# A change to a kernel

A Trainium2 kernel in raw Bass. Each change is traced through the code before it is run; then its result is given, and at the end why.

## The inputs

From the reference program:

~~~python
D_MODEL = 1024
BATCH = 1
SEQ = 256
DEPTH = 2
HEAD_DIM = 64
ROPE_THETA = 500000.0
ROT_DIM = HEAD_DIM // 4
GRID_W = 64
EPS = 1e-6
NEG_INF = -1e30
QBLK = 128
A_HEADS = 3 * D_MODEL // (4 * HEAD_DIM)
A_WIDTH = A_HEADS * HEAD_DIM
A_PATTERNS = ((128, 1), (512, 4), (2048, 16))
B_GROUP_DIM = 64
B_GROUPS = D_MODEL // (4 * B_GROUP_DIM)
B_WIDTH = B_GROUPS * B_GROUP_DIM
B_CHUNK = 128
EVEN_IN = 3 * A_WIDTH + 2 * B_WIDTH
C_HEADS = D_MODEL // (2 * HEAD_DIM)
C_Q_RANK = D_MODEL // 4
C_KV_RANK = D_MODEL // 8
C_NOPE = HEAD_DIM
C_ROPE = HEAD_DIM // 2
C_V = HEAD_DIM
D_HEADS = D_MODEL // (2 * HEAD_DIM)
D_KV_HEADS = 2
D_GROUP = D_HEADS // D_KV_HEADS
D_THETA = 10000.0
ODD_IN = C_Q_RANK + C_KV_RANK + C_ROPE + (D_HEADS + 2 * D_KV_HEADS) * HEAD_DIM
N_EXPERTS = 16
EC_FACTOR = 2
EXPERT_FF = 512
N_Q_HEADS = 8
N_KV_HEADS = 2
GROUP = N_Q_HEADS // N_KV_HEADS
WINDOW = 128
ATTN_BLOCK = WINDOW
Q_WIDTH = N_Q_HEADS * HEAD_DIM
KV_WIDTH = N_KV_HEADS * HEAD_DIM
def setup_inputs(seed=0):
    out = dict(first_inputs(seed))
    for name, value in second_inputs(seed + 1).items():
        if name != "x":
            out[name + "_2"] = value
    return out
def setup_inputs(seed=0):
    import zlib
    import numpy as np
    out = dict(_drawn_inputs(seed))
    spreads = {}
    factors = {'even_gmlp_norm': 2.966,
     'even_b_spatial': 2.881,
     'odd_cq_norm': 8.0,
     'odd_ckv_norm': 8.0,
     'odd_dq_norm': 8.0,
     'odd_dk_norm': 8.0,
     'norm_ffn1_2': 4.677,
     'norm_mix_2': 3.495,
     'norm_ffn2_2': 5.541,
     'attn_sinks_2': 18.126,
     'conv_ln_g_2': 22.343,
     'conv_ln_b_2': 23.126,
     'gate_a_b_2': 51.319,
     'gate_x_b_2': 33.801,
     'norm_final_2': 22.141,
     'conv_b_b_2': 8.0,
     'lru_conv_b_2': 4.944,
     'rel_bias_2': 3.226}
    for name, (base, spread) in spreads.items():
        noise = np.random.default_rng([zlib.crc32(name.encode()), seed]).standard_normal(out[name].shape)
        drawn = base * np.exp(spread * noise) if base else spread * noise
        out[name] = jnp.asarray(drawn.astype(out[name].dtype))
    for name, factor in factors.items():
        out[name] = (out[name] * factor).astype(out[name].dtype)
    return out
~~~

## The kernel

This version passes the check below. Parts that the changes do not touch are left out, as marked.

~~~python
from contextlib import ExitStack
import concourse.bass as bass
import numpy as np
from concourse import mybir
F32 = mybir.dt.float32
F32R = mybir.dt.float32r
ACT = mybir.ActivationFunctionType
ALU = mybir.AluOpType
AX = mybir.AxisListType
P = 128
T = 256
NT = T // P
D = 1024
KD = D // P
SLOT = 4096
RING = 6
EPS, LN_EPS = 1e-6, 1e-5
OFF = -1e30
E, CAP = 16, 32
GRP = P // CAP
# ... lines 21 to 31 left out
HELD = ((2, 0), (2, 1), (2, 2), (3, 0), (3, 1))
AHEAD = len(HELD)
# ... lines 34 to 36 left out
START, N_SLOTS = {}, 0
for _name, _n in STAGES:
    START[_name] = N_SLOTS
# ... lines 40 to 47 left out
    at, out = 0, {}
# ... lines 49 to 55 left out
def build(nc, stream, ahead, params, consts, buckets, final_rows, x_in, out):
    ctx = ExitStack()
    with ctx:
        def sb(name, shape, dt=F32):
            return ctx.enter_context(nc.sbuf_tensor(name, shape, dt))
        def sem(name):
            return ctx.enter_context(nc.semaphore(name))
# ... lines 63 to 78 left out
        bank = [ctx.enter_context(nc.psum_tensor(f"bank{i}", [P, 512], F32)) for i in range(8)]
# ... lines 80 to 84 left out
        ident, flip = cc("ident"), cc("flip")
        gains = pc("gains").rearrange("p (n k) -> p n k", k=KD)
        W = work
# ... lines 88 to 114 left out
        slot_in = [sem(f"slot_in{i}") for i in range(RING)]
        slot_used = [sem(f"slot_used{i}") for i in range(RING)]
# ... lines 117 to 127 left out
        turned = sem("turned")
        turn_out = [sem("turn_out_act"), sem("turn_out_dve")]
# ... lines 130 to 140 left out
        probs_done = sem("probs_done")
        probs_turned = sem("probs_turned")
        probsT_done = sem("probsT_done")
# ... lines 144 to 151 stand in the diff
        hcur_out = [sem("hcur_out_act"), sem("hcur_out_dve")]
        expert_gu = sem("expert_gu")
        expert_silu = sem("expert_silu")
# ... lines 155 to 197 left out
        def loaded(eng, n):
            eng.wait_ge(slot_in[n % RING], 16 * (n // RING + 1))
        def used(eng, n):
            eng.wait_ge(slot_used[n % RING], n // RING + 1)
        def release(ins, n):
            ins.then_inc(slot_used[n % RING], 1)
# ... lines 204 to 217 left out
        route_T = cat[:, :, :].rearrange("p a b -> p (a b)").rearrange("p (k t) -> p k t", k=KD)
# ... lines 219 to 311 left out
        scan_a, scan_b, chosen, placed = (W[0:E, 12544 + T * i:12544 + T * (i + 1)] for i in range(4))
        ones = W[0:E, 13568:13568 + T]
# ... lines 314 to 316 left out
        pick_g = region(14336, (NT, P))
        aff = region(14592, (NT, E))
        posT = region(14624, (NT, E))
        top8 = W[0:E, 14656:14664]
# ... lines 321 to 326 stand in the diff
        TURNS, TURN_AT = [], {}
        for name, groups in (("n0", raw_groups()), ("a", A_GROUPS), ("cat_a", gated_group()), ("n1", route_groups(1)),
                             ("n2", raw_groups()), ("c1", C1_GROUPS), ("c2", C2_GROUPS), ("c3", C3_GROUPS),
# ... lines 330 to 332 left out
            TURN_AT[name] = (len(TURNS), len(TURNS) + len(groups))
            TURNS += groups
        SPLIT_TURNS = ("n0", "cat_a", "n2", "n4", "cat_s", "n6", "n7", "n8", "n9")
        TURN_DONE, totals = [], {}
        for name, (first, end) in TURN_AT.items():
# ... lines 338 to 341 left out
        def turn_pe(pe, name, lo=0, hi=None):
            first, end = TURN_AT[name]
            for g in range(first + lo, end if hi is None else first + hi):
                if g >= 4:
                    pe.wait_ge(*TURN_DONE[g - 4])
                for src, at, rows, cols in TURNS[g][0]:
                    out = bank[g % 4][0:rows, at:at + cols]
                    if name == "s1" and g == end - 1:
                        last = nc.tensor.matmul(out, src, flip, start=True, stop=True)
                    else:
                        last = nc.tensor.transpose(out, src, ident)
                last.then_inc(turned, 1)
        def turn_evac(eng, which, name, lo=0, hi=None):
            first, end = TURN_AT[name]
            for g in range(first + lo, end if hi is None else first + hi):
                if g % 2 != which:
                    continue
                eng.wait_ge(turned, g + 1)
                for dst, (rows, at, n), gain in TURNS[g][1]:
                    src = bank[g % 4][0:rows, at:at + n]
                    if which == 0:
                        last = nc.scalar.activation(dst, src, ACT.Copy, scale=1.0 if gain is None else gain)
                    elif gain is None:
                        last = nc.vector.tensor_copy(dst, src)
                    else:
                        last = nc.vector.tensor_scalar(dst, src, gain, None, ALU.mult)
                last.then_inc(turn_out[which], 1)
# ... lines 369 to 375 left out
        def split_evac(eng, which, name, j):
            g = TURN_AT[name][0] + j - CAT_FROM.get(name, 0)
            if which == 0:
                eng.wait_ge(turned, g + 1)
            else:
                eng.wait_ge(turn_hi, TURN_DONE[g][1])
            left_lo = cat_lo if name.startswith("cat") else norm_lo
            for kk in range(2):
# ... lines 384 to 389 left out
                gain = None if name.startswith("cat") else gains[:, int(name[1:]), k:k + 1]
# ... lines 391 to 397 left out
            last.then_inc(turn_lo if which else turn_hi, 1)
        def turns_out(eng, name):
            first, end = TURN_AT[name]
            for g in range(max(first, end - 2), end):
                eng.wait_ge(*TURN_DONE[g])
# ... lines 403 to 435 left out
        def split_high(act, name, u, it=0):
# ... lines 437 to 439 left out
            elif u % 4 == 0 or (name == "a_in" and u == 3):
                act.wait_ge(slot_in[n % RING], 16 * (n // RING + 1) + 16 * it)
            if u >= depth(name) or name in FOLLOWS_UNITS or name == "r_out":
                act.wait_ge(unit_used, UNIT_BASE[name] + u - depth(name) + 1 + PASS_UNITS * it)
            nc.scalar.activation(high_buf(name, u), raw_unit(name, u), ACT.Copy).then_inc(hi_done, 1)
        def split_low(v, name, u, it=0):
# ... lines 446 to 449 left out
            low.then_inc(slot_used[n % RING] if slot_end(name, u) else lo_done, 1)
        def high_ready(pe, name, u, it=0):
            pe.wait_ge(hi_done, UNIT_BASE[name] + u + 1 + PASS_UNITS * it)
        def low_ready(pe, name, u, it=0):
            n = START[name] + u // 4
            if slot_end(name, u):
                pe.wait_ge(slot_used[n % RING], n // RING + 1 + it)
            else:
                pe.wait_ge(lo_done, LOW_BASE[name] + low_count(name, u) + (PASS_UNITS - RING) * it)
        PROJ, PROJ_AT = [], {}
        SPLIT_PROJ = {"a_in": "n0", "a_out": "cat_a", "c_in": "n2", "c_out": "cat_c", "s_out": "cat_s", "r_out": None}
        TURNED_FROM = {"cat_a": 3, "cat_c": 4, "cat_s": 2}
        def left_ready(pe, name, j):
            turns = SPLIT_PROJ[name]
# ... lines 464 to 469 left out
        def plain(n, width, last=True):
# ... lines 471 to 492 left out
        def split_stage(m):
            for name in SPLIT_PROJ:
                first, end = PROJ_AT[name]
# ... lines 496 to 517 left out
        def split_proj_pe(pe, name, after=None, rows_done=None):
# ... lines 519 to 521 left out
            for m in range(first, end):
# ... lines 523 to 548 left out
                for j in range(4):
# ... lines 550 to 572 left out
                    for kk in range(2):
                        for t in range(NT):
                            mm = nc.tensor.matmul(proj_bank(m, t)[:, 0:width], left_hi[:, 2 * j + kk, t * P:(t + 1) * P],
                                                  low[:, kk, 0:width], start=False, stop=(j == 3 and kk == 1),
                                                  skip_group_check=True)
# ... lines 578 to 580 left out
        def split_proj(eng, which, name, dst=None, midway=None, after=None, among=None, evac=None, factor=None):
            first, end = PROJ_AT[name]
# ... lines 583 to 615 left out
        def proj_copy_one(eng, m, t, dst, scalar=None):
# ... lines 617 to 631 left out
        def proj_copy(eng, name, t, dst):
            first, end = PROJ_AT[name]
# ... lines 634 to 639 left out
        def residual_add(v, name, rows_done=None):
            first, end = PROJ_AT[name]
            for m in range(first, end):
                for t in range(NT):
# ... lines 644 to 654 left out
                    else:
                        add.then_inc(x_ready if m == end - 1 and t == 1 else proj_free[t], 1)
        X_SOURCE = [(x_loaded[1], 16), (x_ready, 1), (scatter_added, 1), (x_ready, 2), (scatter_added, 2), (x_ready, 3),
                    (x_ready, 4), (x_ready, 5), (x_ready, 6), (x_ready, 7), (x_ready, 8), (x_ready, 9)]
        TAILS = ["a_out", "c_out", "ffn0", "s_out", "ffn1", "ffn2", "r_out", "ffn3"]
        PARTS, TAIL_AT, count, tails = {}, {}, 0, 0
        for p, name in ((1, "a_out"), (2, "moe0"), (3, "c_out"), (4, "moe1"), (6, "ffn0"), (7, "s_out"), (8, "ffn1"),
                        (9, "ffn2"), (10, "r_out"), (11, "ffn3")):
            if name.endswith("_out"):
                first, end = PROJ_AT[name]
# ... lines 665 to 677 left out
        PARTS[0] = [(x_loaded[0], 16), (x_loaded[1], 16), (x_loaded[0], 16)]
# ... lines 679 to 686 left out
        SS, MS, RS = 64, 68, 70
        ROWS = [(0, slice(0, 512)), (0, slice(512, 1024)), (1, slice(0, 512)), (1, slice(512, 1024))]
        HALVES = [(0, slice(0, 512)), (1, slice(0, 512)), (0, slice(512, 1024)), (1, slice(512, 1024))]
        ORDER = {6: ROWS, 9: ROWS, 11: ROWS}
# ... lines 691 to 700 left out
        def norm_act(act, p, name):
            scratch, stage = W[:, 13824:14848], STAGE_AFTER.get(name)
            done = SQUARES[p][0]
            for i in range(3):
                t, cols = ORDER[p][i]
                at = SS + 2 * t + cols.start // 512
                act.wait_ge(*PARTS[p][i])
# ... lines 708 to 725 left out
            nc.scalar.activation(xn[:, 0, 0:512], x[:, 0, 0:512], ACT.Copy, scale=stat[:, RS:RS + 1]).then_inc(xn_done[0], 1)
            if late:
                act.wait_ge(*X_SOURCE[p])
                split_high(act, stage, 0)
            act.wait_ge(power_out, POWERS[name + "b"] + 1)
            nc.scalar.activation(xn[:, 1, 512:1024], x[:, 1, 512:1024], ACT.Copy,
                                 scale=stat[:, RS + 1:RS + 2]).then_inc(xn_done[0], 1)
# ... lines 733 to 737 left out
            nc.gpsimd.tensor_tensor(stat[:, dst:dst + w], stat[:, src:src + w], cc("half")[:, 0:w],
                                    ALU.pow).then_inc(power_out, 1)
        def norm_sums(v, p):
            v.wait_ge(*X_SOURCE[p])
# ... lines 742 to 747 left out
        def row_sums(v, p):
            v.wait_ge(*X_SOURCE[p])
# ... lines 750 to 755 left out
        def route_norm_act(act, p, q):
            scratch = W[:, 13824:14848]
            for i in range(3):
                t, cols = HALVES[i]
                act.wait_ge(*PARTS[p][i])
                if i == 2:
# ... lines 762 to 781 stand in the diff
            v.wait_ge(power_out, POWERS[name] + 1)
            nc.vector.tensor_scalar(xn[:, 0, 512:1024], x[:, 0, 512:1024], stat[:, RS:RS + 1], None,
                                    ALU.mult).then_inc(xn_done[1], 1)
# ... lines 785 to 795 left out
        rows, rows_sq = W[:, 0:D], W[:, 2048:2048 + D]
        x_sq = [W[:, 1024:1536], W[:, 1536:2048], W[:, 4096:4608], W[:, 4608:5120]]
        ZX, ZZ, ZM, ZR = 80, 84, 88, 104
        def quarter_ready(eng, p, i):
            eng.wait_ge(*(PARTS[p][i] if i < 3 else X_SOURCE[p]))
        def raw_turn_pe(pe, name, i):
            t = HALVES[i][0]
            quarter_ready(pe, RAW[name], i)
            for j in (2 * (i // 2), 2 * (i // 2) + 1):
# ... lines 805 to 807 left out
                if t == 1:
                    last.then_inc(turned, 1)
# ... lines 810 to 815 left out
        def scale_act(act, name):
            n = 1 + SCALED_HIDDEN.index(name)
            act.wait_ge(scale_turned, n)
            nc.scalar.activation(row_scale, bank[1][:, 0:T], ACT.Copy).then_inc(scale_out, 1)
        def raw_norm_act(act, name):
            p = RAW[name]
            scratch = W[:, 0:1024] if p == 10 else W[:, 13824:14848]
            for i in range(2):
                t, cols = HALVES[i]
# ... lines 825 to 829 left out
        def row_stats_act(act, name):
            p = RAW[name]
            for i in range(2):
                t, cols = HALVES[i]
# ... lines 834 to 836 left out
        def row_stats_dve(v, name):
            p = RAW[name]
            for i in (2, 3):
                t, cols = HALVES[i]
# ... lines 841 to 847 left out
        def c_in_ahead(eng, which):
# ... lines 849 to 851 left out
            for j in range(EARLY):
                split_evac(eng, which, "n2", j)
                if j == 0:
                    eng.wait_ge(*X_SOURCE[2])
                part_of(eng, "c_in", j)
        def raw_norm_dve(v, name, early=0):
# ... lines 858 to 860 left out
            for i in (2, 3):
                t, cols = HALVES[i]
# ... lines 863 to 871 left out
        def double_norm_act(act):
            def square(i):
                t, cols = HALVES[i]
# ... lines 875 to 878 left out
            nc.scalar.activation(rows_sq, rows, ACT.Square).then_inc(rows_squared, 1)
# ... lines 880 to 887 left out
        def double_norm_dve(v):
            def weighted_sum(i):
                cols = HALVES[i][1]
# ... lines 891 to 917 left out
        def norm_pe(pe, q):
            name = f"n{q}"
            first, end = TURN_AT[name]
# ... lines 921 to 942 left out
        HEADS = {
# ... lines 944 to 955 left out
        PAIRS = {name: len(heads) // 2 for name, heads in HEADS.items()}
        PAIR_AT = {"a": 0, "c": PAIRS["a"], "s": PAIRS["a"] + PAIRS["c"]}
# ... lines 958 to 1109 left out
        def rope(v, items, half, signal=None, at=TMP, scratch=W):
# ... lines 1111 to 1193 left out
        def a_mix_pe(pe):
            def after(c, j):
# ... lines 1196 to 1205 left out
                elif c == 4:
                    pe.wait_ge(turn_src, 2)
                    turn_pe(pe, "a")
            split_proj_pe(pe, "a_in", after)
            projected(pe, "a_in")
            turns_out(pe, "a")
# ... lines 1212 to 1218 stand in the diff
        def c_up_dst(t):
            return lambda c: (upq[:, t, 0:512], upq[:, t, 512:768], kc[:, t, :, 0:HD], vC[:, t, :])[c]
        def c_mix_dve(v):
            def latents():
                v.wait_ge(proj_free[0], freed(C_IN, 0))
                v.wait_ge(proj_free[1], freed(C_IN, 1))
                for t in range(NT):
                    for i, cols in enumerate((slice(0, 256), slice(256, 384))):
                        last = nc.vector.tensor_tensor_reduce(xnf[:, 768 + 384 * t + cols.start:768 + 384 * t + cols.stop], uC[:, t, cols],
                                                              uC[:, t, cols], 1.0, 0.0, ALU.mult, ALU.add,
# ... lines 1229 to 1244 left out
            def gained(t, c):
                at, n = (512, 512) if c == 1 else (1024, P)
                v.wait_ge(squared, 2 * (c - 1) + t + 1)
                gain = nc.vector.scalar_tensor_tensor(uC[:, t, at:at + n], proj_bank(C_IN + c, t)[:, 0:n],
                                                      stat[:, RS + t:RS + t + 1], pc("dgain")[:, at - 512:at - 512 + n],
                                                      ALU.mult, ALU.mult)
                return gain.then_inc(heads_out, 1)
# ... lines 1252 to 1338 left out
        def c_mix_pe(pe):
# ... lines 1340 to 1346 left out
            split_proj_pe(pe, "c_in", after)
            projected(pe, "c_up")
            pe.wait_ge(turn_src, 4)
            turn_pe(pe, "c2")
            turns_out(pe, "c2")
            pe.wait_ge(heads_out, 2 * NT)
            def head_turn():
                pe.wait_ge(turn_src, 5)
# ... lines 1355 to 1361 stand in the diff
            back = sum(1 for at in HELD if not first or at < (e, 0))
            n = n0 + 3 * e - back + (0 if first else 3 * GRP)
# ... lines 1364 to 1367 left out
                three.append(None if (e, i) in HELD else n)
                n += 0 if (e, i) in HELD else 1
# ... lines 1370 to 1397 stand in the diff
            mm.then_inc(route_pe, 1)
            pe.wait_ge(route_dve, d + 3)
            for t in range(NT):
# ... lines 1401 to 1407 stand in the diff
                    for gg in range(2):
                        for t in range(NT):
# ... lines 1410 to 1416 stand in the diff
                    na, nb, nd = moe_slots(n0, e, first)
# ... lines 1418 to 1424 stand in the diff
                    def spent(mm, n):
                        if n is None:
                            mm.then_inc(ahead_used, 1)
                        else:
                            release(mm, n)
                    for half, n in enumerate((na, nb)):
                        if e == 0:
                            pe.wait_ge(hcur_out[half], 4 * l + 1 + g)
                        w = weights(half, n).rearrange("p (k m c) -> p k m c", k=4, m=2)
                        for kk in range(4):
                            for j in range(4):
                                mm = nc.tensor.matmul(bank[4 + e % 2][32 * j:32 * j + 32, 0:256],
                                                      hcur[:, 4 * half + kk, e * CAP:(e + 1) * CAP],
                                                      w[:, kk, :, j * P:(j + 1) * P],
                                                      start=(half == 0 and kk == 0), stop=(half == 1 and kk == 3),
                                                      skip_group_check=True)
                        if half == 0:
# ... lines 1442 to 1449 stand in the diff
                        pe.wait_ge(y_out[0], 4 * seen + e)
                        pe.wait_ge(y_out[1], 4 * seen + e)
                    for j in range(4):
                        for i in range(4):
                            mm = nc.tensor.matmul(bank[7][32 * i:32 * i + 32, 0:256],
                                                  actT_e[:, e % 2, j * CAP:(j + 1) * CAP],
                                                  w[:, j, i * 256:(i + 1) * 256], start=(j == 0), stop=(j == 3),
                                                  skip_group_check=True)
# ... lines 1458 to 1460 left out
                    if first and e == 1:
                        others()
# ... lines 1463 to 1468 stand in the diff
                    half, t = divmod(i, 2)
                    mm = nc.tensor.matmul(bank[2 * t + half][:, :], pcur[:, t * P:(t + 1) * P],
                                          ybuf[:, half * 512:(half + 1) * 512], start=first, stop=True,
# ... lines 1472 to 1481 stand in the diff
                last = nc.scalar.activation(hcur[:, k, :], bank[4][:, k * P:(k + 1) * P], ACT.Copy,
                                            scale=gains[:, q, k:k + 1])
            last.then_inc(hcur_out[0], 1)
        def moe_act(act, l, n0):
# ... lines 1486 to 1488 left out
            for t in range(NT):
                last = nc.scalar.activation(aff[:, t, :], route_bank[l][t][:, 0:E], ACT.Exp,
                                            scale=stat[:, RS + t:RS + t + 1], bias=stat[:, 72 + t:73 + t], accum_out=stat[:, 74 + t:75 + t])
            last.then_inc(route_act, 1)
            hcur_act(act, l, q)
            def others():
# ... lines 1495 to 1506 stand in the diff
                        act.wait_ge(ahead_used, AHEAD * l + HELD.index((e, 2)) + 1)
                    else:
                        act.wait_ge(slot_used[nd % RING], nd // RING + 1 + (0 if first else 2 * (g - 1)))
                    for i in range(2):
                        last = nc.scalar.activation(ybuf[32 * e:32 * e + 32, i * 256:(i + 1) * 256],
                                                    bank[7][32 * i:32 * i + 32, 0:256], ACT.Copy)
                    last.then_inc(y_out[0], 1)
                    if first and e == 1:
                        others()
                    if first and e == 2 and l == 1:
# ... lines 1517 to 1525 stand in the diff
                last = nc.vector.tensor_scalar(hcur[:, k, :], bank[5][:, (k - 4) * P:(k - 3) * P], gains[:, q, k:k + 1],
                                               None, ALU.mult)
            last.then_inc(hcur_out[1], 1)
        def moe_dve(v, l, n0):
            q = 1 if l == 0 else 3
            s, a = 5 * l, 2 * l
            v.wait_ge(route_pe, s + 1)
            for t in range(NT):
                last = nc.vector.tensor_reduce(stat[:, 72 + t:73 + t], route_bank[l][t][:, 0:E], AX.X, ALU.max, negate=True)
# ... lines 1535 to 1540 left out
            v.wait_ge(route_pe, s + 2)
            nc.vector.memset(ones, 1.0)
            step(v, nc.vector.tensor_copy(scan_a, rank_bank[l][0][0:E, 0:T]))
            src, dst = scan_a, scan_b
            for _ in range(CAP // 8):
                step(v, nc.vector.max(top8, src))
                step(v, nc.vector.match_replace(dst, top8, src, -1.0))
                src, dst = dst, src
            step(v, nc.vector.tensor_scalar(chosen, src, -1.0, None, ALU.is_equal))
            step(v, nc.vector.tensor_tensor_scan(dst, ones, chosen, 0.0, ALU.mult, ALU.add))
            nc.vector.tensor_tensor(placed, dst, chosen, ALU.mult).then_inc(route_dve, 1)
            v.wait_ge(route_pe, s + 3)
            def picked(places, first, end):
# ... lines 1554 to 1568 left out
            for t in range(NT):
                last = nc.vector.tensor_tensor(pickg[:, t, :].rearrange("p (e c) -> p e c", e=E),
                                               pick[:, t, :].rearrange("p (e c) -> p e c", e=E),
                                               aff[:, t, :].unsqueeze(2).to_broadcast([P, E, CAP]), ALU.mult)
            last.then_inc(route_dve, 1)
            v.wait_ge(route_dve, 6 * l + 5)
            for t in range(NT):
                nc.vector.tensor_scalar(pick[:, t, P:], pick[:, t, P:], stat[:, RS + t:RS + t + 1], None, ALU.mult)
            def others():
# ... lines 1578 to 1584 stand in the diff
                    v.wait_ge(expert_silu, 4 * seen + e + 1)
                    nc.vector.tensor_tensor(act_e[:, e % 2, :], silu_e[:, e % 2, :], bank[4 + e % 2][:, P:2 * P],
# ... lines 1587 to 1592 stand in the diff
                        v.wait_ge(ahead_used, AHEAD * l + HELD.index((e, 2)) + 1)
                    else:
                        v.wait_ge(slot_used[nd % RING], nd // RING + 1 + (0 if first else 2 * (g - 1)))
                    for i in range(2, 4):
                        last = nc.vector.tensor_copy(ybuf[32 * e:32 * e + 32, i * 256:(i + 1) * 256],
                                                     bank[7][32 * i:32 * i + 32, 0:256])
                    last.then_inc(y_out[1], 1)
# ... lines 1600 to 1608 stand in the diff
                    v.wait_ge(scattered, 4 * l + 5)
                else:
                    v.wait_ge(scatter_part, 12 * l + 10 + i)
                xs = x[:, t, cols]
                nc.vector.tensor_tensor(xs, bank[2 * t + cols.start // 512][:, :], xs,
                                        ALU.add).then_inc(scatter_added if i == 3 else x_part, 1)
        def moe_pool(pool, l):
# ... lines 1616 to 1624 stand in the diff
        def hidden_bank(f, which):
            return bank[5 - f % 2 + 2 * which]
        def ffn_pe(pe, i):
            base, name = FT * i, f"ffn{i}"
            turns, first = FFN_TURNS[name], TURN_AT[FFN_TURNS[name]][0]
            def parts(u):
                return (half(name, u).rearrange("p (k c) -> p k c", k=KD) for half in (high_buf, low_buf))
            def hidden(f, u, which, it):
                out = hidden_bank(f, which)[:, 0:T]
# ... lines 1634 to 1642 left out
            def first_hidden():
                units = [(hidden_bank(0, which)[:, 0:T], *parts(u)) for which, u in enumerate((gate_unit(0), up_unit(0)))]
                def by_high(j):
                    pe.wait_ge(turn_hi, TURN_DONE[first + j][1])
# ... lines 1647 to 1650 left out
                def by_low(j):
                    pe.wait_ge(*TURN_DONE[first + j])
# ... lines 1653 to 1688 left out
            def down(f, it=0):
# ... lines 1690 to 1703 left out
                for j in range(4):
                    t, half = j // 2, j % 2
# ... lines 1706 to 1710 left out
                for j in range(4):
                    t, half = j // 2, j % 2
# ... lines 1713 to 2076 left out
        def r_gates_act(act):
# ... lines 2078 to 2095 left out
            nc.scalar.activation(tnh, tnh, ACT.Sqrt, scale=-1.0).then_inc(rec_act, 1)
# ... lines 2097 to 2104 left out
            for j in range(4):
                act.wait_ge(rec_out, j + 1)
                nc.scalar.activation(rec_left[:, 2 * j:2 * j + 2, :], tnh[:, 2 * j:2 * j + 2, :], ACT.Copy).then_inc(rec_hi, 1)
# ... lines 2108 to 2196 left out
        def _(sp):
            first, early = PCOL["gains"][1], CCOL["eps"][1]
            sp.dma_start(con[:, 0:early], consts[:, 0:early]).then_inc(const_in, 16)
            sp.dma_start(par[:, 0:first], params[:, 0:first]).then_inc(const_in, 16)
            for t in range(NT):
                sp.dma_start(x[:, t, :], x_in[t * P:(t + 1) * P, :]).then_inc(x_loaded[t], 16)
# ... lines 2203 to 2205 left out
            for s in range(1, RING):
                if s == 2:
                    sp.dma_start(con[:, early:], consts[:, early:]).then_inc(params_in, 16)
                    sp.dma_start(par[:, first:], params[:, first:]).then_inc(params_in, 16)
                sp.dma_start(ring[:, s, :], stream[s, :, :]).then_inc(slot_in[s], 16)
            def refill(n):
                sp.wait_ge(slot_used[n % RING], n // RING)
                sp.dma_start(ring[:, n % RING, :], stream[n, :, :]).then_inc(slot_in[n % RING], 16)
            def refills(first, end):
                aligned = -(-first // RING) * RING
                for n in range(first, min(aligned, end)):
                    refill(n)
                if aligned // RING < end // RING:
                    with sp.Fori(aligned // RING, end // RING) as r:
                        for s in range(RING):
                            sp.wait_ge(slot_used[s], r)
                            sp.dma_start(ring[:, s, :], stream[bass.ds(r * RING + s, 1), :, :]
# ... lines 2223 to 2234 stand in the diff
                sp.dma_start(kept_slot[:, :], ahead[AHEAD * l + AHEAD - 1, :, :]).then_inc(ahead_in[AHEAD - 1], 16)
# ... lines 2236 to 2246 stand in the diff
                sp.wait_ge(signal, value)
                sp.dma_start(out[t * P:(t + 1) * P, :], x[:, t, :]).then_inc(stored, 16)
            sp.wait_ge(stored, 16 * NT)
        @block.scalar
        def _(act):
            def norm(p, q):
                norm_act(act, p, f"n{q}")
                if f"n{q}" not in SPLIT_TURNS:
                    turn_evac(act, 0, f"n{q}")
# ... lines 2256 to 2309 left out
        def _(pool):
            pool.wait_ge(const_in, 32)
            for name in POWERS:
                src, dst, w = {"gmlp": (80, 104, 8), "latents": (80, 104, 4), "heads_q": (84, 108, 16), "heads_k": (100, 124, 4), "ln": (80, 104, 4), "f0": (ZM, ZR, 4)}\
# ... lines 2314 to 2340 left out
def rope_table(pos, width, theta):
    half = width // 2
# ... lines 2343 to 2358 left out
        "ident": np.eye(P), "flip": np.eye(P)[::-1], "band": tiles(band * 8),
# ... lines 2360 to 2375 left out
def rows(v):
# ... lines 2377 to 2397 left out
def weight_stream(i):
    s = np.zeros((N_SLOTS, P, SLOT), np.float32)
    ahead = np.zeros((2 * AHEAD, P, SLOT), np.float32)
    def put(n, pieces):
        w, at = s[n].reshape(P, KD, 512), 0
# ... lines 2403 to 2467 left out
    stream, ahead = weight_stream(i)
# ... lines 2469 to 2480 left out
~~~

## The check

Each version is built for the chip and then run in the instruction-level simulator with its race detector on. The run must end, and the outputs must be finite and agree with the reference within bounds. A version can fail by a data race, a semaphore race, a deadlock, NaN or inf, wrong values, a read of memory that it has not written, or a refusal by the build. The simulator fills memory that was never written with NaN and refuses most reads of bytes that still belong to an earlier tile.

## Change 1, to the kernel above

~~~diff
--- before.py
+++ after.py
@@ -144,8 +144,9 @@
         heads_done = sem("heads_done")
         norm_done = sem("norm_done")
         cat_hi, cat_low = sem("cat_hi"), sem("cat_low")
+        row_turned, row_out = sem("row_turned"), [sem("row_out_act"), sem("row_out_dve")]
         route_pe, route_act, route_dve = sem("route_pe"), sem("route_act"), sem("route_dve")
-        staged = sem("staged")
+        picked, staged = sem("picked"), sem("staged")
         ahead_in = [sem(f"ahead_in{i}") for i in range(AHEAD)]
         ahead_used = sem("ahead_used")
         gathered = sem("gathered")
@@ -321,6 +322,8 @@
         ahead_buf = [region(0, (SLOT,)), region(SLOT, (SLOT,)),
                      nc.alloc_sbuf_tensor_at("ahead2", [P, SLOT], F32, offset=xn_base),
                      nc.alloc_sbuf_tensor_at("ahead3", [P, SLOT], F32, offset=cat_base), kept_slot]
+        AHEAD_LOADS = (1, 2, 1, 2, 1)
+        EARLY_COLS = 1536
         silu_f = region(2048, (2, T))
         act_f = region(2560, (2, T))
         up_f = region(5120, (2, T))
@@ -762,20 +765,42 @@
                     act.wait_ge(sq_act, SQUARES[p][0] + 1)
                 nc.scalar.activation(scratch[:, 512 * (i % 2):512 * (i % 2) + 512], x[:, t, cols], ACT.Square, scale=D ** -0.5,
                                      accum_out=stat[:, SS + i:SS + i + 1]).then_inc(sq_act, 1)
-                if i:
-                    turn_evac(act, 0, f"n{q}", 2 * i - 2, 2 * i)
+                if i == 1:
+                    turn_evac(act, 0, f"n{q}", 0, 2)
+            for t in range(NT):
+                route_rows_out(act, 0, q, t)
         def route_dve_norm(v, p, q):
+            route_rows_out(v, 1, q, 0)
             norm_sums(v, p)
-            turn_evac(v, 1, f"n{q}", 2, 4)
+            route_rows_out(v, 1, q, 1)
             v.wait_ge(power_out, POWERS[f"n{q}"] + 1)
-        def route_turn_pe(pe, p, q, half):
-            if half == 0:
-                pe.wait_ge(*PARTS[p][0])
-                pe.wait_ge(*PARTS[p][1])
+        def route_turn_pe(pe, p, q):
+            pe.wait_ge(*PARTS[p][0])
+            pe.wait_ge(*PARTS[p][1])
+            turn_pe(pe, f"n{q}", 0, 2)
+        def route_rows_pe(pe, p, q, t):
+            pe.wait_ge(*(X_SOURCE[p] if t else PARTS[p][2]))
+            for j in (2, 3):
+                g = TURN_AT[f"n{q}"][0] + j
+                pe.wait_ge(*TURN_DONE[g - 2 if t else g - 4])
+                for src, at, rows, cols in TURNS[g][0][t::2]:
+                    mm = nc.tensor.transpose(bank[(g - 2 * t) % 4][0:rows, at:at + cols], src, ident)
+                mm.then_inc(turned if t else row_turned, 1)
+        def route_rows_out(eng, which, q, t):
+            l, first = q // 2, TURN_AT[f"n{q}"][0] + 2
+            g = first + (first + which) % 2
+            if t:
+                eng.wait_ge(turned, g + 1)
             else:
-                pe.wait_ge(*PARTS[p][2])
-                pe.wait_ge(*X_SOURCE[p])
-            turn_pe(pe, f"n{q}", 2 * half, 2 * half + 2)
+                eng.wait_ge(row_turned, 2 * l + 1 + g - first)
+            cols = slice(t * P, (t + 1) * P)
+            for dst, (rows, at, n), gain in TURNS[g][1]:
+                bank_cols = bank[(g - 2 * t) % 4][:, at + t * P:at + (t + 1) * P]
+                if which:
+                    last = nc.vector.tensor_scalar(dst[:, cols], bank_cols, gain, None, ALU.mult)
+                else:
+                    last = nc.scalar.activation(dst[:, cols], bank_cols, ACT.Copy, scale=gain)
+            last.then_inc(turn_out[which] if t else row_out[which], 1)
         def norm_dve(v, p, q):
             name, stage = f"n{q}", STAGE_AFTER.get(f"n{q}")
             row_sums(v, p)
@@ -1212,7 +1237,7 @@
             def gated_turn():
                 turn_pe(pe, "cat_a")
             attend_pe(pe, "a", gated_turn)
-            split_proj_pe(pe, "a_out", rows_done=lambda: route_turn_pe(pe, 1, 1, 0))
+            split_proj_pe(pe, "a_out", rows_done=lambda: route_turn_pe(pe, 1, 1))
         ropeC = cc("ropeC").rearrange("p (n t c) -> p n t c", n=2, t=NT)
         ropeD = cc("ropeD").rearrange("p (n t c) -> p n t c", n=2, t=NT)
         C_IN = PROJ_AT["c_in"][0]
@@ -1355,7 +1380,7 @@
                 turn_pe(pe, "c3")
                 turns_out(pe, "c3")
             attend_pe(pe, "c", head_turn)
-            split_proj_pe(pe, "c_out", rows_done=lambda: route_turn_pe(pe, 3, 3, 0))
+            split_proj_pe(pe, "c_out", rows_done=lambda: route_turn_pe(pe, 3, 3))
         router = pc("router").rearrange("p (l k e) -> p l k e", l=2, k=KD)
         iota = cc("iota")
         def moe_slots(n0, e, first):
@@ -1370,28 +1395,34 @@
             return three
         route_bank = [[bank[4 + 2 * t + PROJ_AT[name][0] % 2] for t in range(NT)] for name in ("a_out", "c_out")]
         rank_bank = [[bank[5 + 2 * t - PROJ_AT[name][0] % 2] for t in range(NT)] for name in ("a_out", "c_out")]
-        def gather_pe(pe, chosen_at):
-            for k in range(KD):
+        def gather_pe(pe, half):
+            for k in range(4 * half, 4 * half + 4):
                 for t in range(NT):
-                    mm = nc.tensor.matmul(bank[4 + k // 4][:, (k % 4) * P:(k % 4 + 1) * P], x[:, t, k * P:(k + 1) * P],
-                                          chosen_at(t), start=(t == 0), stop=(t == NT - 1))
-                if k % 4 == 3:
-                    mm.then_inc(gathered, 1)
+                    mm = nc.tensor.matmul(bank[4 + half][:, (k % 4) * P:(k % 4 + 1) * P], x[:, t, k * P:(k + 1) * P],
+                                          pick_g[:, t, :], start=(t == 0), stop=(t == NT - 1))
+            mm.then_inc(gathered, 1)
         def moe_pe(pe, l, n0):
             s, a, d = 5 * l, 2 * l, 6 * l
             p = q = 1 + 2 * l
             turns = TURN_AT[f"n{q}"][0]
-            def logits(ks):
-                for k in ks:
-                    if k % 2 == 0:
+            def logit(k, t):
+                return nc.tensor.matmul(route_bank[l][t][:, 0:E], route_T[:, k, t * P:(t + 1) * P],
+                                        router[:, l, k, :], start=(k == 0), stop=(k == KD - 1), skip_group_check=True)
+            route_rows_pe(pe, p, q, 0)
+            for k in range(4):
+                if k % 2 == 0:
+                    pe.wait_ge(*TURN_DONE[turns + k // 2])
+                for t in range(NT):
+                    logit(k, t)
+            route_rows_pe(pe, p, q, 1)
+            for t in range(NT):
+                for k in range(4, KD):
+                    if t:
                         pe.wait_ge(*TURN_DONE[turns + k // 2])
-                    for t in range(NT):
-                        mm = nc.tensor.matmul(route_bank[l][t][:, 0:E], route_T[:, k, t * P:(t + 1) * P],
-                                              router[:, l, k, :], start=(k == 0), stop=(k == KD - 1))
-                return mm
-            logits(range(4))
-            route_turn_pe(pe, p, q, 1)
-            logits(range(4, 8)).then_inc(route_pe, 1)
+                    else:
+                        pe.wait_ge(row_out[(turns + k // 2) % 2], l + 1)
+                    mm = logit(k, t)
+            mm.then_inc(route_pe, 1)
             pe.wait_ge(route_dve, d + 2)
             for t in range(NT):
                 mm = nc.tensor.transpose(rank_bank[l][0][0:E, t * P:(t + 1) * P], aff[:, t, :], ident)
@@ -1401,7 +1432,8 @@
                 mm = nc.tensor.transpose(rank_bank[l][1][:, t * E:(t + 1) * E], placed[:, t * P:(t + 1) * P], ident[0:E, 0:E])
             mm.then_inc(route_pe, 1)
             pe.wait_ge(route_dve, d + 4)
-            gather_pe(pe, lambda t: pick_g[:, t, :])
+            gather_pe(pe, 0)
+            gather_pe(pe, 1)
             def others():
                 pe.wait_ge(route_dve, d + 5)
                 for b in range(2):
@@ -1410,7 +1442,7 @@
                             mm = nc.tensor.transpose(bank[b][:, gg * T + t * P:gg * T + (t + 1) * P],
                                                      pickg[:, t, (2 * b + gg) * P:(2 * b + gg + 1) * P], ident)
                     mm.then_inc(route_pe, 1)
-            def group(g, first):
+            def group(g, first, final=False):
                 seen = 4 * l + g
                 later = 0 if first else 32 * (g - 1)
                 for e in range(GRP):
@@ -1418,7 +1450,7 @@
                     def weights(i, n):
                         if n is None:
                             b = HELD.index((e, i))
-                            pe.wait_ge(ahead_in[b], 16 * (l + 1))
+                            pe.wait_ge(ahead_in[b], 16 * AHEAD_LOADS[b] * (l + 1))
                             return ahead_buf[b]
                         pe.wait_ge(slot_in[n % RING], 16 * (n // RING + 1) + later)
                         return slot(n)
@@ -1442,8 +1474,14 @@
                             spent(mm, na)
                         else:
                             mm.then_inc(expert_gu, 1)
+                    ahead_gather = e == GRP - 1 and not final
+                    if ahead_gather:
+                        pe.wait_ge(picked, 3 * l + g + 1)
+                        gather_pe(pe, 0)
                     pe.wait_ge(expert_act, 4 * seen + e + 1)
                     nc.tensor.transpose(bank[6][:, 0:P], act_e[:, e % 2, :], ident).then_inc(expert_turned, 1)
+                    if ahead_gather:
+                        gather_pe(pe, 1)
                     pe.wait_ge(expert_actT, 4 * seen + e + 1)
                     w = weights(2, nd).rearrange("p (j c) -> p j c", j=4)
                     if e >= 1:
@@ -1463,6 +1501,8 @@
                 if first:
                     pe.wait_ge(route_act, a + 2)
                     pe.wait_ge(route_dve, d + 6)
+                else:
+                    pe.wait_ge(staged, 3 * l + g)
                 pe.wait_ge(y_out[0], 4 * seen + 4)
                 pe.wait_ge(y_out[1], 4 * seen + 4)
                 for i in range(4):
@@ -1472,10 +1512,9 @@
                                           skip_group_check=True)
                     mm.then_inc(scattered if i == 3 else scatter_part, 1)
             group(0, True)
-            with pe.Fori(1, E // GRP) as g:
-                pe.wait_ge(staged, 3 * l + g)
-                gather_pe(pe, lambda t: pick_g[:, t, :])
+            with pe.Fori(1, E // GRP - 1) as g:
                 group(g, False)
+            group(E // GRP - 1, False, True)
         def hcur_act(act, l, q, g=0):
             act.wait_ge(gathered, 8 * l + 1 + 2 * g)
             for k in range(4):
@@ -1495,12 +1534,14 @@
                 act.wait_ge(route_pe, s + 4)
                 nc.scalar.activation(pcur, bank[0][:, 0:T], ACT.Copy)
                 nc.scalar.activation(putT[:, 1, :], bank[0][:, T:2 * T], ACT.Copy).then_inc(route_act, 1)
-            def group(g, first):
+            def group(g, first, final=False):
                 seen = 4 * l + g
                 for e in range(GRP):
                     nd = moe_slots(n0, e, first)[2]
                     act.wait_ge(expert_gu, 4 * seen + e + 1)
                     nc.scalar.activation(silu_e[:, e % 2, :], bank[4 + e % 2][:, 0:P], ACT.Silu).then_inc(expert_silu, 1)
+                    if e == GRP - 1 and not final:
+                        hcur_act(act, l, q, g + 1)
                     if e == 0:
                         act.wait_ge(scattered, seen + 1)
                     if nd is None:
@@ -1517,9 +1558,9 @@
                         act.dma_start(W[:, 0:D], bass.AP(tensor=final_rows.tensor, offset=0, ap=[[0, P], [1, D]]))\
                            .then_inc(final_in, 16)
             group(0, True)
-            with act.Fori(1, E // GRP) as g:
-                hcur_act(act, l, q, g)
+            with act.Fori(1, E // GRP - 1) as g:
                 group(g, False)
+            group(E // GRP - 1, False, True)
         def hcur_dve(v, l, q, g=0):
             v.wait_ge(gathered, 8 * l + 2 + 2 * g)
             for k in range(4, KD):
@@ -1578,7 +1619,7 @@
                 v.wait_ge(route_pe, s + 5)
                 nc.vector.tensor_copy(putT[:, 2:4, :].rearrange("p a b -> p (a b)"),
                                       bank[1][:, :]).then_inc(route_dve, 1)
-            def group(g, first):
+            def group(g, first, final=False):
                 seen = 4 * l + g
                 for e in range(GRP):
                     nd = moe_slots(n0, e, first)[2]
@@ -1587,6 +1628,8 @@
                                             ALU.mult).then_inc(expert_act, 1)
                     v.wait_ge(expert_turned, 4 * seen + e + 1)
                     nc.vector.tensor_copy(actT_e[:, e % 2, :], bank[6][:, 0:P]).then_inc(expert_actT, 1)
+                    if e == GRP - 1 and not final:
+                        hcur_dve(v, l, q, g + 1)
                     if e == 0:
                         v.wait_ge(scattered, seen + 1)
                     if nd is None:
@@ -1600,9 +1643,9 @@
                     if first and e == 1:
                         others()
             group(0, True)
-            with v.Fori(1, E // GRP) as g:
-                hcur_dve(v, l, q, g)
+            with v.Fori(1, E // GRP - 1) as g:
                 group(g, False)
+            group(E // GRP - 1, False, True)
             for i in range(4):
                 t, cols = HALVES[i]
                 if i == 3:
@@ -1616,9 +1659,11 @@
             pool.wait_ge(route_act, 2 * l + 2)
             pool.wait_ge(route_dve, 6 * l + 6)
             with pool.Fori(1, E // GRP) as g:
+                pool.wait_ge(gathered, 8 * l + 2 * g)
+                for t in range(NT):
+                    copy = nc.gpsimd.tensor_copy(pick_g[:, t, :], W[:, bass.ds(g * P + 8192 + 512 * t, P)])
+                copy.then_inc(picked, 1)
                 pool.wait_ge(scattered, 4 * l + g + 1)
-                for t in range(NT):
-                    nc.gpsimd.tensor_copy(pick_g[:, t, :], W[:, bass.ds(g * P + 8192 + 512 * t, P)])
                 nc.gpsimd.tensor_copy(pcur, W[:, bass.ds(g * T + 10240, T)]).then_inc(staged, 1)
         NEXT_FFN = {"ffn1": "ffn2", "ffn2": "r_in"}
         FFN_TURNS = {"ffn0": "n4", "ffn1": "n6", "ffn2": "n7", "ffn3": "n9"}
@@ -2223,12 +2268,22 @@
                                          .rearrange("a p n -> (a p) n")).then_inc(slot_in[s], 16)
                 for n in range(max(aligned, end // RING * RING), end):
                     refill(n)
+            def ahead_part(l, i, first, end):
+                sp.dma_start(ahead_buf[i][:, first:end], ahead[AHEAD * l + i, :, first:end]).then_inc(ahead_in[i], 16)
+            def load_early(l):
+                name = "c" if l else "a"
+                if l:
+                    sp.wait_ge(ahead_used, AHEAD * l)
+                ahead_part(l, 3, SLOT // 2, SLOT)
+                sp.wait_ge(heads_done, PAIR_AT[name] + PAIRS[name])
+                ahead_part(l, 0, 0, SLOT)
+                ahead_part(l, 1, 0, EARLY_COLS)
             def load_ahead(l):
                 sp.wait_ge(x_ready, l + 1)
-                for i in range(AHEAD - 1):
-                    if i == AHEAD - 2:
-                        sp.wait_ge(route_pe, 5 * l + 1)
-                    sp.dma_start(ahead_buf[i][:, :], ahead[AHEAD * l + i, :, :]).then_inc(ahead_in[i], 16)
+                ahead_part(l, 1, EARLY_COLS, SLOT)
+                ahead_part(l, 2, 0, SLOT)
+                sp.wait_ge(route_pe, 5 * l + 1)
+                ahead_part(l, 3, 0, SLOT // 2)
             def load_kept(l):
                 if l:
                     sp.wait_ge(ahead_used, AHEAD * l)
@@ -2236,11 +2291,15 @@
             marks = [START["moe0"] + RING, START["moe1"] + RING]
             refills(RING, RING + 2)
             load_kept(0)
-            refills(RING + 2, marks[0])
+            refills(RING + 2, START["moe0"] + 4)
+            load_early(0)
+            refills(START["moe0"] + 4, marks[0])
             load_ahead(0)
             refills(marks[0], START["moe1"] + 1)
             load_kept(1)
-            refills(START["moe1"] + 1, marks[1])
+            refills(START["moe1"] + 1, START["moe1"] + 4)
+            load_early(1)
+            refills(START["moe1"] + 4, marks[1])
             load_ahead(1)
             refills(marks[1], N_SLOTS)
             for t, (signal, value) in enumerate(((x_half, 1), (x_ready, 10))):
~~~

### Trace

1. The hunks in order.
 - Semaphores `row_turned`, `row_out[2]` and `picked` are added.
 - `AHEAD_LOADS = (1, 2, 1, 2, 1)` and `EARLY_COLS = 1536` are added.
 - The route norm's turn groups 2 and 3 are split by row tile: `route_rows_pe`, `route_rows_out`. Banks `(g - 2t) % 4`.
 - `rows_done` now calls `route_turn_pe(pe, p, q)`, which turns groups 0 and 1 only.
 - `gather_pe` works by half into bank 4 or 5, always from `pick_g`.
 - `moe_pe`: logits reordered; the gather for group g+1 moves into expert 3 of group g; the last group is peeled.
 - `moe_act` and `moe_dve`: `hcur` for g+1 moves into expert 3; last group peeled.
 - `moe_pool`: the `pick_g` copy waits on `gathered` and signals `picked`; the `pcur` copy still waits on `scattered`.
 - SP: buffers 0, 1 and 3 of the ahead set are loaded in parts earlier.

2. Row turns on PE. Let F = `TURN_AT["n1"][0]`; groups F..F+3, F+j in bank (F+j)%4. For t=0, g=F+2 waits `TURN_DONE[g-4]` and writes bank g%4; for t=1 it waits `TURN_DONE[g-2]` (F, F+1) and writes bank (g-2)%4, the bank of group F or F+1. Those were evacuated, so the wait covers the reuse. Does t=1 land on columns that clash with t=0? Different banks: g%4 and (g-2)%4 never coincide. `TURNS[g][0][t::2]` needs sources alternating by t; `route_groups` is left out, but evac reads columns `at + t*P` per dst with width P, which matches a list of (k,t) pairs. The next turn groups in sequence are n2's, from F+4; group F used bank F%4. That bank was also rewritten by t=1 of F+2. The evacuation of t=1 increments `turn_out`, i.e. `TURN_DONE[F+2]`, and F+4 does not itself wait for it. However n2 comes after the whole MoE on PE, whose `pe.wait_ge(*TURN_DONE[turns + k // 2])` with k=4..7, t=1 covers F+2 and F+3. Closed.

3. Counts of the row semaphores. `row_turned`: per layer two increments, j=2 then 3; the reader waits `2l + 1 + g - first`, so 1 and 2 in layer 0, 3 and 4 in layer 1. `row_out[which]`: one per layer, waited at l+1 with index `(turns + k//2) % 2`; the evacuating engine is chosen by g = first + (first+which)%2, which has g%2 == which, as `(first + (first+which)%2) % 2 = which`. `turned` keeps four increments per route norm: two from `turn_pe`, two from t=1. `turn_out` gets F or F+1's and F+2/F+3's once each. `turn_evac(act,0,...,0,2)` covers the ACT half of groups 0, 1.

4. Does DVE evacuate the odd group of 0 and 1? Old `route_dve_norm` shows `turn_evac(v, 1, ..., 2, 4)` after `norm_sums`, so the 0..2 evacuation stood elsewhere; nothing removed it. The DVE caller is left out, and the order there is unchanged. DVE's new `route_rows_out(v,1,q,0)` before `norm_sums` waits for `row_turned`; PE's first rows need `PARTS[p][2]` and `TURN_DONE[g-4]`, produced by the residual adds already issued on DVE. No cycle. t=1 needs `X_SOURCE[p]`, also the residual add, and TURN_DONE of F, F+1, which ACT and DVE give earlier.

5. ACT order. Loop i=0..2, then rows t=0, 1. i==1 evacuates F-group; no wait of PE on the later sq_act is visible. Logits with `start=(k == 0)`, `stop=(k == KD-1)`: route_bank[l][0] and [1] are different banks (4+2t+...). For k≥4 t=0 all first, then t=1; accumulation per bank stays in order. Reading `route_T[:, k, t]` for k=4,5 t=0 waits the row_out of group F+2. Good. Do row banks (0..3) collide with route banks 4..7? No.

6. Does t=1's transpose into the bank of F, with an earlier reader of that bank, matter? ACT or DVE read of F is complete by TURN_DONE. t=0 evac by the same engine reads another bank. Closed.

7. Ahead gather. In group g at e=3, PE has issued gate/up into bank 4+3%2=5. `gather_pe(pe,0)` then writes bank 4. Bank 4 was last used by expert 2: SiLU reads bank 4 cols 0:128 and DVE reads cols 128:256. PE at e=2 waited `expert_act` 4·seen+3, which follows both. Good. `gather_pe(pe,1)` writes bank 5 after waiting `expert_act` ≥ 4·seen+4, which follows expert 3's SiLU and DVE multiply. Good. The next group's e=0 gate/up writes bank 4: it waits `hcur_out[half]` ≥ 4l+1+g; half 0 waits the ACT one, which read bank 4. e=1 writes bank 5: half=1 of e=0 waited `hcur_out[1]`. Good.

8. `hcur` reuse. ACT `hcur_act(g+1)` overwrites `hcur[:, 0:4]` once `gathered` ≥ 8l+1+2(g+1). gather 0 is issued after expert 3's gate/up matmuls on PE, which complete in program order, so readers are done. `gathered` counts: first gather 8l+1, 8l+2; group 0's gather 8l+3, 8l+4; wait for g=1: 8l+3, 8l+4. Last g=3: 8l+7, 8l+8. Eight per layer. `hcur_out` 4 per layer.

9. `pick_g`. Pool at g waits `gathered` ≥ 8l+2g: g=1 → 8l+2, initial gather done; `picked` 3l+g. PE group g waits 3l+g+1. Trip g=0: 3l+1; g=2: 3l+3. Good. Source at 8192+512t, `pick`, columns g·128: t scaled at cols P: by DVE before `route_dve` 6 in `others()`. `pool.wait_ge(route_dve, 6l+6)` holds. Deadlock at group 0? `others()` runs at e=1 in PE, ACT, DVE; e=3 comes later. Fine. Pool writing `pick_g` then `inc` on only the second copy: t=0's copy carries none. Engine completion on Pool: core k serves its own partitions; the second instruction's completion needs all eight cores done, and each does the first before the second. The old code had the same shape with `staged`.

10. `pcur`: Pool waits `scattered` 4l+g+1... For g=1 the value is 4l+2. Group 0's scatter gives 4l+1; is that a hang? The printed tail waits `v.wait_ge(scattered, 4 * l + 5)` at the end and ACT's e==0 waits `seen+1` = 4l+g+1, met at g=0 by 1 before any layer-0 scatter, so an extra increment exists per scheme (l=1 end is 9). Since the final i==3 wait is 4l+5 after 4 groups in layer 0 gives 5, one increment precedes. Thus g=1 → 4l+2 follows group 0's scatter. PE waits `staged` 3l+g before the scatter of g. Good.

11. `ybuf` in e==0 waits `scattered` seen+1 as before. Expert 3's PE order: `expert_turned` then gather 1; DVE actT copy, then `hcur_dve` waits gather 1, then ybuf copy. PE down of e=3 waits `y_out` 4·seen+3, prior ones. ACT: SiLU, then `hcur_act`, needing `picked`, independent of ACT's later work. No cycle. In the Fori, `picked` for g=1 waits 3l+2: Pool g=2 needs the previous Pool trip, which waits `scattered` 4l+2 (group 0), then `gathered` 8l+4. Satisfied.

12. Ahead loads. `ahead_in[1]`: early cols 0:1536, then 1536:4096, two DMAs, wait 32(l+1). `[3]`: halves, 32(l+1). Both DMAs must land for 32; next layer's loads: `[3]` early waits `ahead_used` AHEAD. `[0]` comes after it too. Sound. Memory: buffer 0 is W[0:4096], buffer 1's first part W[4096:5632], loaded once `heads_done` ≥ PAIR_AT+PAIRS. Who touches W[0:5632] after heads are done, during a_out? `x_sq` W[1024:2048] and W[4096:5120] and `rows` W[0:D] belong to the double norm. The norm scratch is W[13824:14848]. `ahead3`'s upper half lies at `cat_base` + 8192 bytes and loads, for l=0, with no wait at all beyond `refills(..., START["moe0"]+4)`.

13. What occupies that upper half? `route_T` is `cat` viewed as [k, t]: KD·T = 2048 floats = 8192 bytes, so the first half is `cat` and the second half lies beyond it; hence the wait on `route_pe` only for 0:SLOT//2. Owner of the upper half: lines left out; the split left operand (`cat_lo`, `left_hi`) is declared there. Last refill before it, slot moe0+3, requires slot moe0−3 used, the last slot of `a_in`. For layer 1, `ahead_used` ≥5 orders moe0 users only, and refill moe1+3 requires slot moe1−3 used, the slot of `c_up`. The race detector needs sem order: slot_used by `a_in`'s low split on DVE, or for layer 1 the PE release of `c_up`, gives some. Whether a_out's own `cat_lo` region lies there is not printed; the split at half suggests it does not.

14. `heads_done` with W[0:5632]: attention probabilities and q/k/v regions live in W, and heads_done at the last pair implies that PE has finished reading its operands; `cat_a` turning reads source from W or another region, unprinted. The choice 1536 points to a boundary at 5632, where live data starts.

15. Weighed: counters, banks and loop edges close. The riskiest printed access is `gather_pe(pe, 1)` over bank 5, closed by `pe.wait_ge(expert_act, 4 * seen + e + 1)`; the early loads into W and the cat half rest partly on unprinted regions, where a data race is the remaining risk. The forecast is a pass.

Verdict before the run: it passes the check (chance of passing: 69 in 100).

### Result

The version passed the check. It also gave the right result on a Trainium2 chip.

## Why change 1 passed

A near version deadlocked:

~~~text
DeadlockException: Deadlock detected!
simulate(): machine quiescent with 8 timeline(s) still parked — deadlock:
  Core 0: PE waits for ACT, ACT waits for PE.
  The program has branches, so an instruction said to be still to come may never run.
  Core 0: PE is stuck at I-13688 (FusedRegOps, just before kernel.py:1468): hcur_out_act (Sem173) is 1 and must be >= 2. ACT I-794 (Activation, kernel.py:1521) would add 1, but comes 176 instructions after I-513, where ACT is stuck.
[cut]
~~~

From that version to this one:

~~~diff
--- before.py
+++ after.py
@@ -1443,5 +1443,5 @@
                                                      pickg[:, t, (2 * b + gg) * P:(2 * b + gg + 1) * P], ident)
                     mm.then_inc(route_pe, 1)
-            def group(g, first, last=False):
+            def group(g, first, final=False):
                 seen = 4 * l + g
                 later = 0 if first else 32 * (g - 1)
@@ -1475,5 +1475,5 @@
                         else:
                             mm.then_inc(expert_gu, 1)
-                    ahead_gather = e == GRP - 1 and not last
+                    ahead_gather = e == GRP - 1 and not final
                     if ahead_gather:
                         pe.wait_ge(picked, 3 * l + g + 1)
@@ -1535,5 +1535,5 @@
                 nc.scalar.activation(pcur, bank[0][:, 0:T], ACT.Copy)
                 nc.scalar.activation(putT[:, 1, :], bank[0][:, T:2 * T], ACT.Copy).then_inc(route_act, 1)
-            def group(g, first, last=False):
+            def group(g, first, final=False):
                 seen = 4 * l + g
                 for e in range(GRP):
@@ -1541,5 +1541,5 @@
                     act.wait_ge(expert_gu, 4 * seen + e + 1)
                     nc.scalar.activation(silu_e[:, e % 2, :], bank[4 + e % 2][:, 0:P], ACT.Silu).then_inc(expert_silu, 1)
-                    if e == GRP - 1 and not last:
+                    if e == GRP - 1 and not final:
                         hcur_act(act, l, q, g + 1)
                     if e == 0:
@@ -1620,5 +1620,5 @@
                 nc.vector.tensor_copy(putT[:, 2:4, :].rearrange("p a b -> p (a b)"),
                                       bank[1][:, :]).then_inc(route_dve, 1)
-            def group(g, first, last=False):
+            def group(g, first, final=False):
                 seen = 4 * l + g
                 for e in range(GRP):
@@ -1629,5 +1629,5 @@
                     v.wait_ge(expert_turned, 4 * seen + e + 1)
                     nc.vector.tensor_copy(actT_e[:, e % 2, :], bank[6][:, 0:P]).then_inc(expert_actT, 1)
-                    if e == GRP - 1 and not last:
+                    if e == GRP - 1 and not final:
                         hcur_dve(v, l, q, g + 1)
                     if e == 0:
~~~

The place most easily broken is the Python name of the new flag. In ACT's `group`, the loop over `e` assigns `last = nc.scalar.activation(ybuf[...` on each trip; DVE's does `last = nc.vector.tensor_copy(ybuf[...`. The passing signature `def group(g, first, final=False)` uses a name that no printed line of those bodies rebinds, so `if e == GRP - 1 and not final:` still reads the argument at e=3 and emits `hcur_act` and `hcur_dve` for g+1.

The near version called the flag `last`. By e=3 it held the instruction object from the earlier trips, truthy, as the rename alone removing the deadlock shows, so `not last` was false and neither call was built. PE had no such rebinding in its printed lines and still expects the refill: for l=0, g=1 it waits `hcur_out[0]` at 4·0+1+1 = 2. The message agrees: `hcur_out_act` "is 1 and must be >= 2", the 1 coming from the first `hcur_act`. The next increment, I-794, lies 176 instructions after ACT's stuck point and is likely layer 1's. ACT is likely held at `expert_gu` of group 1. DVE's same omission is read from the code; the printed message names only ACT and PE. The rule, that a rebound parameter loses its argument, comes from the code.

The trace in hindsight. These two details are false, and neither was decisive. Step 1 says that buffer 0 is loaded in parts, but `ahead_part(l, 0, 0, SLOT)` loads it whole. Step 4 credits `TURN_DONE[g-4]` to the residual adds, but it stands for the evacuation of an earlier turn group. Steps 7, 8 and 11 decided it: banks 4 and 5 are free before each gather half, `gathered` rises by eight and each `hcur_out` by four per layer, and the Pool loop closes. The miss is that step 8's four per layer assumed `hcur_act` is emitted at e=3; no step checked that `final` survives the loop body, which is where the near version broke. Step 10 inferred an earlier `scattered` increment from `4 * l + 5`; its source is left out. Steps 4, 13 and 14 rest on left-out lines. The pass shows that the early loads into `W` and the upper half at `cat_base` raised no race in this run, and the chip result was right.

To carry over. When a flag parameter is added to a builder function, check that no assignment inside its loops rebinds that name before the test, and count the producer's increments from the calls actually emitted.
